# A change to a kernel

A Trainium2 kernel in raw Bass. Each change is traced through the code before it is run; then its result is given, and at the end why.

## The inputs

From the reference program:

~~~python
D_MODEL = 1024
BATCH = 1
SEQ = 256
DEPTH = 2
CHUNK = 64
N_A_LAYERS = DEPTH // 2
N_B_LAYERS = DEPTH - N_A_LAYERS
A_HEADS = 8
A_HEAD_K = 128
A_HEAD_V = 128
A_QK_WIDTH = A_HEADS * A_HEAD_K
A_V_WIDTH = A_HEADS * A_HEAD_V
A_CONV = 4
A_CONV_WIDTH = 2 * A_QK_WIDTH + A_V_WIDTH
A_IN_WIDTH = 2 * A_QK_WIDTH + 2 * A_V_WIDTH + 2 * A_HEADS
B_HEADS = 16
B_HEAD_DIM = 64
B_WIDTH = B_HEADS * B_HEAD_DIM
LEFT_CHUNKS = 8
BAND = (LEFT_CHUNKS + 1) * CHUNK
REL_CLIP = 256
FFN_DIM = 2816
FFN_CONV = 3
EPS = 1e-6
NEG_INF = -1e30
DEPTH_2 = 1
CTX_LEN = 256
GRID_W = 64
RET_HEADS = 4
RET_DK = 128
RET_DV = 128
RET_CHUNK = 128
RET_W = RET_HEADS * RET_DV
RET_SCALE = RET_DK ** -0.5
ATT_HEADS = 8
ATT_KV_HEADS = 2
ATT_GROUP = ATT_HEADS // ATT_KV_HEADS
ATT_HD = 64
ATT_W = ATT_HEADS * ATT_HD
ATT_SCALE = ATT_HD ** -0.5
Q_BLOCK = 128
MIX_W = RET_W + ATT_W
D_FF = 4 * D_MODEL
ROPE_BASE = 10000.0
RQ_OFF = 0
RK_OFF = RQ_OFF + RET_HEADS * RET_DK
RG_OFF = RV_OFF + RET_W
def setup_inputs(seed=0):
    out = dict(first_inputs(seed))
    for name, value in second_inputs(seed + 1).items():
        if name != "x":
            out[name + "_2"] = value
    return out
def setup_inputs(seed=0):
    import zlib
    import numpy as np
    out = dict(_drawn_inputs(seed))
    spreads = {}
    factors = {'a_out_norm': 4.377,
     'kv_norm': 8.0,
     'b_norm': 8.0,
     'b_rel_bias': 4.945,
     'f_norm': 2.922,
     'f_conv_b': 5.925,
     'final_norm': 2.784,
     'norm1_g_2': 8.0,
     'norm2_g_2': 8.0,
     'ret_gn_g_2': 8.0,
     'q_norm_g_2': 8.0,
     'k_norm_g_2': 8.0,
     'final_norm_g_2': 2.738}
    for name, (base, spread) in spreads.items():
        noise = np.random.default_rng([zlib.crc32(name.encode()), seed]).standard_normal(out[name].shape)
        drawn = base * np.exp(spread * noise) if base else spread * noise
        out[name] = jnp.asarray(drawn.astype(out[name].dtype))
    for name, factor in factors.items():
        out[name] = (out[name] * factor).astype(out[name].dtype)
    return out
~~~

## The kernel

This version passes the check below. Parts that the changes do not touch are left out, as marked.

~~~python
from contextlib import ExitStack, contextmanager
import numpy as np
import concourse.bass as bass
from concourse import mybir
F32 = mybir.dt.float32
F32R = mybir.dt.float32r
ALU = mybir.AluOpType
ACT = mybir.ActivationFunctionType
AX = mybir.AxisListType.X
P = 128
SEQ = 256
TT = SEQ // P
D = 1024
KD = D // P
# ... lines 15 to 30 left out
BLOCKS = {}
# ... lines 32 to 35 left out
    BLOCKS[_name] = (_n, _count)
# ... lines 37 to 52 left out
BANK = {}
_e = 0
for _name, (_b, _count) in BLOCKS.items():
    BANK[_name] = _e
# ... lines 57 to 59 left out
MOD_TILES = 48
# ... lines 61 to 67 left out
COLS = {}
# ... lines 69 to 89 left out
STAGED = {}
_s = 0
for _name in ("qkv", "wo_a", "up0", "wo_b", "up1", "wo_c", "ff1"):
    STAGED[_name] = _s
    _s += BLOCKS[_name][1]
STAT = {n: i for i, n in enumerate(("f0", "kv", "f1", "ctx", "x2", "n1", "n2", "fin"))}
TURN = {n: i for i, n in enumerate(("a", "f0", "kv", "f1", "ctx", "n1", "n2"))}
SCALED = {n: i for i, n in enumerate(("a", "f0", "kv", "q", "f1", "ctx", "n1", "n2"))}
GAINED = {n: i for i, n in enumerate(("a", "f0", "kv", "q", "f1", "n2"))}
SHIFTED = {n: i for i, n in enumerate(("ctx", "n1"))}
READY = {}
_c = 0
for _name in SCALED:
    READY[_name] = _c
    _c += 4
NORMED = {n: i for i, n in enumerate(("a", "ctx", "n1"))}
TAPS = {"qkv": 0, "up0": 24, "up1": 68}
GATES_AT = (4, 6, 7)
OUT_DONE = (3, 4, 6, 8)
OUT_UNITS = ((0, 1), (1, 1), (0, 0), (1, 0), (2, 1), (2, 0), (3, 1), (3, 0))
DOWN_TURN_BANKS = (4, 6, 5, 7)
RES = {"down0": 4, "down1": 8, "x2": 10, "ff2": 15, "fin": 16}
# ... lines 112 to 117 stand in the diff
LAST_TURN = {"f0": "wo_a", "f1": "wo_b"}
HALVES = (slice(0, 64), slice(64, 128))
DECAYS = (2, 3, 0, 1)
RET_BANKS = (0, 3, 0, 3)
RET_OUT = (2, 2, 2, 1)
ATT_PAIR = ((4, 5), (6, 7))
# ... lines 124 to 130 left out
class Steps:
    def __init__(self, eng, sem):
        self.eng, self.sem, self.n, self.base = eng, sem, 0, 0
# ... lines 134 to 142 left out
    def loop(self, i, turns, each):
# ... lines 144 to 148 left out
        self.n = first + turns * each
def turns(eng, count, body, steps=None, each=0, between=None, before_last=None):
    head = count % 4 or 4
    for j in range(head):
        body(0, j)
    if between:
        between()
    n = (count - head) // 4
    tail = 4 if n == 1 or before_last else 0
    n -= tail // 4
    if n > 0:
        with eng.Fori(0, n) as i:
            if steps is None:
                for j in range(4):
                    body(i, head + j)
            else:
                with steps.loop(i, n, 4 * each):
                    for j in range(4):
                        body(i, head + j)
    for j in range(count - tail, count) if count > head else ():
        if before_last and j == count - 1:
            before_last()
        body(0, j)
def one(m):
    return bass.ds(m, 1)
def build(nc, a, out):
    with ExitStack() as ctx:
        def sb(name, shape, dt=F32, where=ctx):
            return where.enter_context(nc.sbuf_tensor(name, shape, dt))
        def sem(name):
            return ctx.enter_context(nc.semaphore(name))
# ... lines 180 to 184 left out
        xH = sb("xH", [P, KD, SEQ], F32R)
        xL = sb("xL", [P, KD, SEQ], F32R)
# ... lines 187 to 190 left out
        stage = sb("stage", [P, 2, 2, SEQ])
# ... lines 192 to 194 left out
        modc = sb("modc", [P, MOD_TILES, 2])
# ... lines 196 to 204 left out
        rdiag, rcol = rd[:, 0], rd[:, 1]
# ... lines 206 to 210 left out
        def place(kib, *names):
            with ExitStack() as s:
                if kib:
                    sb(f"pad_{names[0][0]}", [P, int(kib * 256)], where=s)
                return [sb(*n, where=s) for n in names]
        xn, xv, qk_t, rv, sg, aqkv, cakv = place(
            0, ("xn", [P, TT, D]), ("xv", [P, KD, SEQ]), ("qk_t", [P, TT, D]), ("rv", [P, TT, 512]), ("sg", [P, TT, 512]),
            ("aqkv", [P, TT, 768]), ("cakv", [P, TT, 256]))
        akT, dec, st_r, st_a, st_p = place(
            40, ("akT", [P, 512]), ("dec", [P, 4, TT, RET_H]), ("st_r", [P, 4, 8]), ("st_a", [P, TT, 2, 12]), ("st_p", [P, 3, 4]))
        yL, = place(22.1875, ("yL", [P, KD, SEQ], F32R))
        yH, = place(47.9375, ("yH", [P, KD, SEQ], F32R))
        row_f1, = place(43.75, ("row_f1", [P, D]))
        ctx_in, _, xcH, xcL, xvc, wt, tb, rows_c = place(
# ... lines 225 to 227 left out
        ckv, aqn, asq = place(0, ("ckv", [P, TT, D]), ("aqn", [P, TT, 10, ATT_D]), ("asq", [P, 12, ATT_D]))
        aqT, = place(43.75, ("aqT", [P, 4, SEQ]))
        rope, = place(56, ("rope", [P, TT, D]))
        rqT, rkT, sT01, o_r, kcn, rt = place(
            64.1875, ("rqT", [P, RET_H, SEQ]), ("rkT", [P, RET_H, SEQ]), ("sT01", [P, 2, 512]), ("o_r", [P, TT, RET_H, P]),
            ("kcn", [P, TT, 2, ATT_D]), ("rt", [P, 4, 10, 32]))
        s_fb, = place(81.1875, ("s_fb", [P, 2, RET_H, P]))
        sT3, = place(86.1875, ("sT3", [P, 512]))
        sT = (sT01[:, 0], sT01[:, 1], rd[:].rearrange("p a n -> p (a n)"), sT3[:])
        ap_, = place(8, ("ap_", [P, 2, TT, 512]))
        apT = [x[:].rearrange("p a b n -> p (a b) n") for x in (stage, cv)]
# ... lines 239 to 244 stand in the diff
            sb("pad_m", [P, 2 * TT * D], where=s)
            baw = sb("baw", [P, KD, 16], where=s)
            baH = sb("baH", [P, KD, 16], F32R, where=s)
            baL = sb("baL", [P, KD, 16], F32R, where=s)
        with ExitStack() as s:
            tok = sb("tok", [P, TT, QKV_TILES, HK], where=s)
# ... lines 251 to 261 left out
        sel = stage[:].rearrange("p a b n -> p (a b n)")[:, 0:7 * P].rearrange("p (k n) -> p k n", k=7)
        q_sq_rows = tok[:, :, 0:8].rearrange("p t h n -> p h t n")
        P_ = feat[:, 16:24, :].rearrange("p a (b c) -> p (a b) c", b=2)
        modw2, = place(80.1875, ("modw2", [P, MOD_RING, D]))
# ... lines 266 to 281 left out
        ps = [ctx.enter_context(nc.psum_tensor(f"ps{b}", [P, 512], F32)) for b in range(8)]
# ... lines 283 to 298 left out
        unit_done = sem("unit_done")
        bank_free = sem("bank_free")
        unstaged = sem("unstaged")
# ... lines 302 to 310 left out
        val_dve = sem("val_dve")
        x_bank = sem("x_bank")
        r_dve = sem("r_dve")
        r_pe = sem("r_pe")
        r_done = sem("r_done")
        tap_done = sem("tap_done")
# ... lines 317 to 322 stand in the diff
        hf_done = sem("hf_done")
        win_done = sem("win_done")
        x_hi = sem("x_hi")
        x_ready = sem("x_ready")
        res_done = sem("res_done")
        act_s = sem("act_s")
# ... lines 329 to 418 left out
        def U(name):
            return 2 * BLOCKS[name][0]
# ... lines 421 to 430 left out
        r_order = ("up0", "k", "up1", "ff1")
# ... lines 432 to 437 left out
        def _(sp):
# ... lines 439 to 445 left out
            def feature_major(name, w, at):
                wk = w.rearrange("(k p) n -> p k n", p=P)
                def body(i, j):
# ... lines 449 to 451 left out
            def token_major(name, w, c0, order=None):
                wk = w.rearrange("(k p) n -> p k n", p=P)
                def body(i, j):
# ... lines 455 to 467 left out
            def rows_of(name, w):
                wk = w.rearrange("(k p) n -> k p n", p=P)
                def body(i, j):
# ... lines 471 to 496 left out
        def _(pe):
            mm = nc.tensor.matmul
            def three(o, l, r, first, last, check=False):
                mm(o, l[0], r[0], start=first, stop=False, skip_group_check=check)
                mm(o, l[0], r[1], start=False, stop=False, skip_group_check=check)
                return mm(o, l[1], r[0], start=False, stop=last, skip_group_check=check)
            def bank(name, i, j):
                e = BANK[name] + j
                if not (isinstance(i, int) and e < 4):
                    pe.wait_ge(bank_free, i * 4 + (e - 3))
                return ps[e % 4]
# ... lines 508 to 510 left out
            def row_scale(name):
                e = r_order.index(name)
                pe.wait_ge(bank_free, BANK[name])
                pe.wait_ge(r_dve, 2 * e + 2)
                mm(ps[(BANK[name] + 3) % 4][:, 0:SEQ], K_["ones"], rdiag[:], start=True, stop=True).then_inc(r_pe, 1)
            def first_block(b, name, x, n):
                if n == "a":
                    for f in range(2):
                        w = [y.rearrange("p (k n) -> p k n", k=KD) for y in w_unit(0, 8, U(name) + f)]
                        for k in range(KD):
                            if f == 0 and k % 2 == 0:
                                pe.wait_ge(x_ready, READY[n] + k // 2 + 1)
                            last = three(b[:, f * SEQ:(f + 1) * SEQ], [y[:, k] for y in w], [y[:, k] for y in x],
                                         k == 0, k == KD - 1)
                        last.then_inc(unit_done, 1)
                    return
                w = [[y.rearrange("p (k n) -> p k n", k=KD) for y in w_unit(0, 8, U(name) + f)] for f in range(2)]
                for k in range(KD):
                    if k == 3 and n in LAST_TURN:
                        pe.wait_ge(unstaged, STAGED[LAST_TURN[n]] + 4)
                        turn_pair(3, AUX + 3)
                    if k % 2 == 0:
                        pe.wait_ge(x_ready, READY[n] + k // 2 + 1)
                    for f in range(2):
                        last = three(b[:, f * SEQ:(f + 1) * SEQ], [y[:, k] for y in w[f]], [y[:, k] for y in x],
                                     k == 0 and f == 0, k == KD - 1, check=True)
                        if k == KD - 1:
                            last.then_inc(unit_done, 1)
            def feature_major(name, x, between=None, n=None, ahead_of=None, before_last=None):
                def body(i, j):
                    if ahead_of and isinstance(i, int):
                        ahead_of(j)
                    if name in r_order and j == 3:
                        pe.wait_ge(r_done, r_order.index(name) + 1)
# ... lines 545 to 547 left out
                    for f in range(2) if not (n and isinstance(i, int) and j == 0) else ():
# ... lines 549 to 552 left out
                        last.then_inc(unit_done, 1)
# ... lines 554 to 558 left out
            def token_half(b, i, c, x, g, s, t):
# ... lines 560 to 563 left out
                if t == TT - 1:
                    last.then_inc(unit_done, 1)
# ... lines 566 to 573 left out
            def token_major(name, x, after=None, needs=None, halves=(0, 1)):
                def body(i, j):
# ... lines 576 to 579 left out
            def last_products(count, acc):
# ... lines 581 to 596 left out
                for j in tiles:
                    product(ps[0][:, 0:256], j, 1, 768, j == tiles[0]).then_inc(unit_done, 1)
            def down(name, count, between=None):
                acc = [ps[AUX + 2 * t + c] for t in range(TT) for c in range(2)]
                def body(i, j):
# ... lines 602 to 604 left out
                    for t in range(TT):
                        for c in range(2):
                            if first and name == "ff2":
                                pe.wait_ge(bank_free, BANK["ff1"] + FF2_TILES // 2 - 3 + 2 * t + c)
                            done = three(acc[2 * t + c][:], [y[:, j % SPLIT, t * P:(t + 1) * P] for y in (aH, aL)],
                                         [y[:, c * 512:(c + 1) * 512] for y in w], first, last, check=True)
                    done.then_inc(unit_done, 1)
# ... lines 612 to 625 left out
                for t in range(TT):
                    for j in (count - 2, count - 1):
                        done = last_tiles(j, t, 1, w[j], j == count - 1)
                        if t == 1:
                            done.then_inc(unit_done, 1)
# ... lines 631 to 638 left out
            def turn_added(name, j):
                for b in {0: (), 1: (0,), 2: (1,), 3: (2,) if name in LAST_TURN.values() else (2, 3)}[j]:
                    pe.wait_ge(unstaged, STAGED[name] + b + 1)
# ... lines 642 to 650 left out
            def ready(n):
                pe.wait_ge(x_ready, READY[n] + 4)
            def gate_sums():
                pe.wait_ge(g_dve, 4)
                pe.wait_ge(bank_free, BANK["qkv"] + 9)
# ... lines 656 to 724 left out
            def delta_pe():
# ... lines 726 to 739 left out
                for e, l in enumerate(LEVELS):
# ... lines 741 to 749 left out
                    for g in range(4):
                        if e == 0 and g == 0:
                            pe.wait_ge(bank_free, BANK["z"] + 4)
# ... lines 753 to 808 left out
            def band_scores(i):
                pe.wait_ge(bank_free, BANK["q"] + i // 2 + 1)
# ... lines 811 to 826 left out
            def band_y(i):
                pe.wait_ge(bank_free, BANK["v"] + i // 2 + 1)
# ... lines 829 to 862 left out
            def ret_turn(part):
                pe.wait_ge(y_rows, part + 1)
                pe.wait_ge(m_od, 3 + part)
# ... lines 866 to 870 left out
            def win_pe(X, C):
                bw = BANK["win"]
                def weights(u, k):
                    return [y.rearrange("p (k n) -> p k n", k=k) for y in w_unit(0, 8, U("win") + u)]
# ... lines 875 to 977 left out
                for u in (0, 1):
                    pe.wait_ge(x_ready, READY["n1"] + 2 * u + 2)
                    narrow(3, u, X).then_inc(unit_done, 1)
                for u in (2, 3):
                    wide((0, 3), u, X, 1 if u == 2 else None).then_inc(unit_done, 1)
                for u in (4, 5):
                    wide((1, 2), u, C)
                    wide((0, 3), u, X).then_inc(unit_done, 1)
                for u in range(6, 10):
                    wide((1, 2), u, X, 3 if u == 6 else None).then_inc(unit_done, 1)
                for u in range(10, 14):
                    wide((0, 3), u, C, 5 if u == 10 else None)
                    wide((1, 2), u, X, 7 if u == 10 else None).then_inc(unit_done, 1)
# ... lines 991 to 995 left out
                wide((0, 3), 14, X, 9).then_inc(unit_done, 1)
                states()
                att_turn(0)
                wide((0, 3), 15, X).then_inc(unit_done, 1)
# ... lines 1000 to 1003 left out
                wide((0, 3), 16, X, rows=(1,)).then_inc(unit_done, 1)
# ... lines 1005 to 1007 left out
                wide((0, 3), 17, X).then_inc(unit_done, 1)
                pe.wait_ge(m_tact, 1)
                narrow(1, 18, X).then_inc(unit_done, 1)
                att_turn(1)
                narrow(1, 19, X).then_inc(unit_done, 1)
# ... lines 1013 to 1020 left out
                narrow(1, 20, X, (1,)).then_inc(unit_done, 1)
# ... lines 1022 to 1033 left out
                narrow(1, 21, X, (1,)).then_inc(unit_done, 1)
# ... lines 1035 to 1040 left out
            X, Y = [xH, xL], [yH, yL]
            X, Y = [xH, xL], [yH, yL]
# ... lines 1043 to 1067 left out
            feature_major("q", X)
            values_and_band([x2H, x2L])
            token_major("wo_b", X, lambda j: turn_added("wo_b", j), needs=last_band)
            feature_major("up1", Y, n="f1")
            def context_turned():
                pe.wait_ge(bank_free, BANK["win"])
                turn_rows("ctx", ctx_in, 0)
            down("down1", F_TILES, between=context_turned)
            ready("ctx")
            win_pe(X, [xcH, xcL])
            pe.wait_ge(m_od, RET_H)
            def mixer_out(x):
                b = {}
                for u, (j, s) in enumerate(OUT_UNITS):
# ... lines 1082 to 1085 left out
                    if s == 1:
                        b[j] = bank("wo_c", 0, j)
# ... lines 1088 to 1093 left out
                    if u in (4, 5, 7):
                        pair = (4, 5, 7).index(u)
                        pe.wait_ge(unstaged, STAGED["wo_c"] + pair + 1)
                        turn_pair(pair, AUX + pair)
            def shifted_up():
                def weights(i, c):
                    return [y.rearrange("p (k n) -> p k n", k=KD) for y in w_unit(i, 8, c)]
                def tile(o, w, k):
                    mm(o[:, 0:SEQ + 2], w[0][:, k], nH[:, k, 0:SEQ + 2], start=k == 0, stop=False, skip_group_check=True)
                    mm(o[:, 0:SEQ], w[0][:, k], nL[:, k], start=False, stop=False, skip_group_check=True)
# ... lines 1104 to 1109 stand in the diff
                    if isinstance(i, int) and j == 0:
                        w = [weights(i, U("ff1") + f) for f in range(2)]
                        for k in range(KD):
                            if k == 3:
                                pe.wait_ge(unstaged, STAGED["wo_c"] + 4)
                                turn_pair(3, AUX + 3)
                            if k % 2 == 0:
                                pe.wait_ge(x_ready, READY["n2"] + k // 2 + 1)
                            for f in range(2):
                                last = tile(o[f], w[f], k)
                                if k == KD - 1:
                                    last.then_inc(unit_done, 1)
                    else:
                        for f in range(2):
                            w = weights(i, U("ff1") + 2 * j + f)
                            for k in range(KD):
                                last = tile(o[f], w, k)
# ... lines 1127 to 1133 stand in the diff
        @block.scalar
        def _(act):
            st = Steps(act, act_s)
            fn = nc.scalar.activation
            def hi(i, per, c):
                if isinstance(i, int) and c >= UNITS:
                    return
                act.wait_ge(unit_in[c % RAW], i * (16 * per // RAW) + 16 * (c // RAW + 1))
                if not (isinstance(i, int) and c < SPLIT):
                    act.wait_ge(unit_done, i * per + (c - SPLIT + 1))
                fn(slot(wH, c), raw[:, c % RAW], ACT.Copy).then_inc(hi_done, 1)
            def ahead(i, c):
                hi(i, 8, c + SPLIT)
                hi(i, 8, c + SPLIT + 1)
            def blocks(name, evacuate, after=None):
                def body(i, j):
                    act.wait_ge(unit_done, i * 8 + (U(name) + 2 * j + 2))
                    evacuate(i, j, ps[(BANK[name] + j) % 4]).then_inc(bank_free, 1)
                    ahead(i, U(name) + 2 * j)
                    if after:
                        after(i, j)
                turns(act, BLOCKS[name][1], body)
            def turned_pair(n, turn, b, bank, gain, oH):
                act.wait_ge(x_ready, READY[n])
                act.wait_ge(turned, 4 * TURN[turn] + b + 1)
                for k in (2 * b, 2 * b + 1):
                    last = fn(oH[:, k], ps[bank][:, (k % 2) * SEQ:(k % 2 + 1) * SEQ], ACT.Identity, scale=gain(k))
                last.then_inc(x_bank, 1)
            def added(name, n, gain, after=None):
                def part(j):
                    act.wait_ge(unstaged, STAGED[name] + j + 1)
# ... lines 1165 to 1169 left out
                for j in range(4):
# ... lines 1171 to 1175 left out
                    act.wait_ge(unit_done, U(name) + 2 * j + 2)
                    act.wait_ge(unstaged, STAGED[name] + j - 1)
# ... lines 1178 to 1186 left out
            def projected(name):
                def part(j):
                    act.wait_ge(unstaged, STAGED[name] + j + 1)
# ... lines 1190 to 1196 left out
                for j in range(4):
# ... lines 1198 to 1202 left out
                    if j < 3:
                        act.wait_ge(unit_done, U(name) + OUT_DONE[j])
                        act.wait_ge(unstaged, STAGED[name] + j - 1)
# ... lines 1206 to 1216 left out
            def staging(name, func=ACT.Copy, after=None, before=None, before_last=None, unrolled=False):
                def body(i, j):
# ... lines 1219 to 1221 left out
                    act.wait_ge(unit_done, i * 8 + (U(name) + 2 * j + 2))
                    if not (isinstance(i, int) and n < 2):
                        act.wait_ge(unstaged, i * 4 + (n - 1))
                    b = ps[(BANK[name] + j) % 4]
                    fn(stage[:, n % 2].rearrange("p a b -> p (a b)"), b[:], func).then_inc(bank_free, 1)
# ... lines 1227 to 1236 left out
            def made(name, m):
                if name == "ff2":
                    act.wait_ge(unstaged, STAGED["ff1"] + m // 2 + 1)
# ... lines 1240 to 1247 left out
            def down(name, count, context=None):
                def part(i, j):
                    m = j + SPLIT
                    act.wait_ge(unit_done, i * 4 + (U(name) + j + 1))
                    fn(aH[:, m % SPLIT], act_a[:, one(i * 4 + m)].rearrange("p a n -> p (a n)"),
                       ACT.Copy).then_inc(a_hi, 1)
                def body(i, j):
# ... lines 1255 to 1271 left out
            def scaled(n, turn, gain, bias, oH, xv=xv, banks=(4, 5, 6, 7)):
                if READY[n]:
                    act.wait_ge(x_ready, READY[n])
# ... lines 1275 to 1319 left out
            def delta_front_act():
                def z(j):
                    act.wait_ge(unit_done, U("z") + 2 * j + 2)
# ... lines 1323 to 1355 left out
            def delta_act():
# ... lines 1357 to 1360 left out
                def banks(first, bank, o):
                    for hb in range(2):
                        act.wait_ge(scan_pe, first + hb)
                        cp(o(4 * hb), ps[bank + hb][:].rearrange("p (a b) -> p a b", a=4)).then_inc(scan_act, 1)
# ... lines 1365 to 1397 left out
            def band_hi(i):
                act.wait_ge(y_pe, BAND_Y + i + 1)
                cp(xH[:, i], ps[ATT_PAIR[i % 2][1]][:, 256:512]).then_inc(y_hi, 1)
            def values_and_band():
                def v_rows(j):
                    act.wait_ge(unit_done, U("v") + 2 * j + 2)
# ... lines 1404 to 1408 left out
                act.wait_ge(bank_free, BANK["v"])
# ... lines 1410 to 1424 left out
            def win_act():
# ... lines 1426 to 1431 left out
                def unit_filled(u):
                    act.wait_ge(unit_done, U("win") + u + 1)
                def out(bank, o):
                    cp(o, ps[bank][:]).then_inc(bank_free, 1)
                def out2(bank, o):
                    cp(o, ps[bank][:].rearrange("p (t n) -> p t n", t=TT)).then_inc(bank_free, 1)
# ... lines 1438 to 1467 left out
                def ret_turned(n, bank, o):
                    act.wait_ge(m_turn, n)
                    cp(o[:, 0:2].rearrange("p a b -> p (a b)"), ps[bank][:]).then_inc(m_tact, 1)
                junk = rope[:].rearrange("p t (n c) -> p (t n) c", c=P)
                def ret_stats(step):
                    if step == "sum":
                        act.wait_ge(m_od, 2)
                    else:
                        act.wait_ge(gn_dve, 1 if step == "square" else 2)
# ... lines 1477 to 1486 left out
                def ret_hi(part):
                    act.wait_ge(y_pe, RET_Y + part + 1)
                    n = DECAYS[2 * part]
                    cp(zH[:, n:n + 2].rearrange("p a b -> p (a b)"), ps[2 + part][:]).then_inc(y_hi, 1)
# ... lines 1491 to 1595 left out
            def silu_a(i, j):
                n = STAGED["qkv"] + j
                act.wait_ge(unstaged, i * 4 + (n + 1))
                fn(feat[:, bass.ds((i * 4 + j) * 2, 2)], cv[:, n % 2], ACT.Silu).then_inc(silu_done, 1)
            def input_block(j):
                b = ps[(BANK["qkv"] + j) % 4]
                hi(0, 8, U("qkv") + 2 * j + SPLIT)
                act.wait_ge(unit_done, U("qkv") + 2 * j + 2)
# ... lines 1604 to 1608 left out
                if j >= 2:
                    act.wait_ge(unstaged, j - 1)
                cp(stage[:, j % 2].rearrange("p a b -> p (a b)"), b[:]).then_inc(bank_free, 1)
# ... lines 1612 to 1625 left out
            def ffn(l):
# ... lines 1627 to 1631 left out
                def silu(i, j):
                    act.wait_ge(unstaged, i * 4 + (STAGED[up] + j + 1))
                    o = cv[:, (STAGED[up] + j) % 2, 0]
                    fn(o, o, ACT.Silu).then_inc(silu_done, 1)
                def body(i, j):
                    ahead(i, U(up) + 2 * j)
                    n, m = STAGED[up] + j, i * 4 + j
                    act.wait_ge(bank_free, i * 4 + (BANK[up] + j + 1))
                    if not (isinstance(i, int) and j < 2):
                        act.wait_ge(prod_done, i * 4 + (PRODS[down_] + j - 1))
                    for f in range(2):
                        c = m + f * F_TILES
                        fn(cv[:, n % 2, f], stage[:, n % 2, f], ACT.Identity,
                           scale=cols[:, one(COLS[wname][0] + (F_TAPS - 1) * 2 * F_TILES + c)],
                           bias=cols[:, one(COLS[f"f_bias{l}"][0] + c)]).then_inc(tap_done, 1)
# ... lines 1647 to 1650 left out
                down(down_, F_TILES, None if l == 0 else lambda: scaled(
                    "ctx", "ctx", lambda k: gs1[:, k, 1:2], lambda k: modc[:, k, 1:2], xcH, xvd, banks=(0, 1, 2, 3)))
            ffn(0)
            def part(c):
# ... lines 1655 to 1660 left out
            part(0)
            scaled("kv", "kv", lambda k: col("kv_norm", k), no, x2H, banks=DOWN_TURN_BANKS)
            part(1)
            for j in (2, 3):
                hi(0, 4, U("k") + j)
            scaled("q", "kv", lambda k: col("b_norm", k), no, xH, banks=DOWN_TURN_BANKS)
            for j in range(4):
                ahead(0, U("k") + 2 * j)
            act.wait_ge(pool_s, 1)
            st.put(fn(st_b[:, 0, 2, 0:1], mhalf[:, 0:1], ACT.Exp))
            for j in range(4):
                ahead(0, U("q") + 2 * j)
# ... lines 1673 to 1682 left out
                        if c == 1:
                            q.then_inc(sq_done, 1)
            two_norms(0)
            two_norms(1)
            for j in (2, 3):
                hi(0, 4, U("win") + j)
# ... lines 1689 to 1697 stand in the diff
                    last = fn(s, s, ACT.Relu, bias=shift_out[:, n % 2, f:f + 1])
                last.then_inc(relu_done, 1)
            turns(act, BLOCKS["ff1"][1], rectified, before_last=first_tiles("ff2"))
            down("ff2", FF2_TILES)
            for n, (t, k, c) in enumerate(((0, 0, slice(0, 512)), (1, 0, slice(0, 512)), (0, 1, slice(512, D)),
                                           (1, 1, slice(512, 768)), (1, 2, slice(768, D)))):
# ... lines 1704 to 1710 left out
            fn(hf[:, 0], hf[:, 0], ACT.Identity, scale=rstd[:, 0:1]).then_inc(fin_act, 1)
            act.wait_ge(fin_pool, 2)
            act.wait_ge(rstd_done, STAT["fin"] + 2)
            fn(hf[:, 1, 0:512], hf[:, 1, 0:512], ACT.Identity, scale=rstd[:, 1:2]).then_inc(fin_act, 1)
# ... lines 1715 to 1717 left out
        def _(pool):
# ... lines 1719 to 1749 left out
            def four_of(x):
                return x.unsqueeze(1).broadcast_to([x.shape[0], 4, x.shape[1]])
            ptt = nc.gpsimd.tensor_tensor
# ... lines 1753 to 1759 left out
            ptt(t8, x, x, ALU.mult).then_inc(pool_s, 1)
            pool.wait_ge(arg_dve, 4)
            pool.wait_ge(lo_done, U("z") + SPLIT - 1)
            for g in range(4):
                part = slice(4 * g, 4 * g + 4)
                ptt(AT[:, part], AT[:, part], four_of(cst[:, CONSTS["upT"][0]:CONSTS["upT"][0] + P]), ALU.add).then_inc(arg_pool, 1)
            for g in range(4):
                pool.wait_ge(m_dve, g + 1)
                o, i = (y[:, 4 * g:4 * g + 4].rearrange("p x (b j) -> p x b j", j=8) for y in (U_, T_))
                ptt(o, i, band8.unsqueeze(1).unsqueeze(3).broadcast_to([P, 4, 16, 8]), ALU.mult).then_inc(a8_pool, 1)
            pool.wait_ge(unstaged, 12)
            x = eye.rearrange("p (b k) -> p k b", k=8)[:, 1:8].unsqueeze(3).broadcast_to([P, 7, 16, 8])
            ptt(sel.rearrange("p k (b j) -> p k b j", j=8), x, x, ALU.mult).then_inc(sel_pool, 1)
# ... lines 1773 to 1776 left out
            ptt(vb, r32[:, 2, 16:32], beta, ALU.mult).then_inc(pool_s, 1)
# ... lines 1778 to 1781 left out
            for o, x in ((tok[:, 0, 16:24], vb[:, 0:8]), (tok[:, 1, 16:24], vb[:, 8:16])):
                ptt(o, o, wide(x, HK), ALU.mult).then_inc(scan_pool, 1)
            pool.wait_ge(bank_free, BANK["z"] + 4)
            pool.wait_ge(at_dve, 4)
            for t in range(TT):
                z = zs[:, t].rearrange("p (a b) -> p a b", a=8)
                ptt(z, z, rows_a[:, 0:128].unsqueeze(1).broadcast_to([P, 8, 128]), ALU.mult).then_inc(scan_pool, 1)
            mod_fetch(4)
            pool.wait_ge(tok_act, 6)
            ptt(tok[:, 0, 8:16], tok[:, 0, 8:16], wide(ke[:, 0:8], HK), ALU.mult).then_inc(scan_pool, 1)
# ... lines 1792 to 1797 left out
            pool.wait_ge(unstaged, STAGED["wo_a"] + 4)
# ... lines 1799 to 1832 left out
            pool.wait_ge(sg_act, 1)
            pool.wait_ge(tables_in, 32)
            for part in range(2):
                c = slice(DECAYS[2 * part] * P, (DECAYS[2 * part] + 2) * P)
                x = rows_c[:, c].unsqueeze(1).broadcast_to([P, TT, 2 * P])
                ptt(sg[:, :, c], sg[:, :, c], x, ALU.mult).then_inc(sg_pool, 1)
# ... lines 1839 to 1844 stand in the diff
            gate_load(1, gate1)
            pool.wait_ge(unstaged, STAGED["wo_c"] + 4)
            pool.dma_start(rows_f[:], a["rows_c"][:, 1664:2688].partition_broadcast(P).rearrange("p a n -> p (a n)")).then_inc(final_in, 16)
            pool.wait_ge(final_in, 16)
            for t in range(TT):
                pool.wait_ge(res_done, RES["x2"] + t + 1)
                ptt(hf[:, t, 0:512], h[:, t, 0:512], rows_f[:, 0:512], ALU.mult).then_inc(fin_pool, 1)
# ... lines 1852 to 1855 left out
        def _(dve):
# ... lines 1857 to 1859 left out
            stt = nc.vector.scalar_tensor_tensor
# ... lines 1861 to 1866 left out
            def rest(o, x, hi):
                return tt(o, x, hi.bitcast(F32), ALU.subtract)
# ... lines 1869 to 1873 left out
            def ahead(i, c):
                lo(i, 8, c + SPLIT)
                lo(i, 8, c + SPLIT + 1)
            def mod_sums(n):
                for _ in range(n):
# ... lines 1879 to 1885 left out
                    nc.vector.tensor_tensor_reduce(o, w, (gate1, gate2)[v][:], 1.0, 0.0, ALU.mult, ALU.add,
                                                   modc[:, m, v:v + 1]).then_inc(mod_used, 1)
            mod_at = [(m, v) for m in range(MOD_TILES) for v in range(mod_products(m))[::-1]]
            def blocks(name, before=None, each=0, before_last=None, after=None, between=None):
                def body(i, j):
# ... lines 1891 to 1896 left out
            def free(name, i, j):
                dve.wait_ge(bank_free, i * 4 + (BANK[name] + j + 1))
# ... lines 1899 to 1907 left out
            def turned_pair(n, b, bank, gain, oH, oL):
# ... lines 1909 to 1912 left out
                last.then_inc(x_ready, 1)
            def scaled(n, turn, gain, bias, oH, oL, xv=xv, banks=(4, 5, 6, 7)):
# ... lines 1915 to 1918 left out
                dve.wait_ge(x_ready, READY[n])
                e = SHIFTED[n]
                for b in range(4):
# ... lines 1922 to 1927 left out
                    rest(oL[:, 2 * b:2 * b + 2], xv[:, 2 * b:2 * b + 2], oH[:, 2 * b:2 * b + 2]).then_inc(x_ready, 1)
# ... lines 1929 to 1934 left out
            def down(name, count, context=None):
                def body(i, j):
# ... lines 1937 to 1957 left out
                for c in range(2):
                    for t in range(TT):
# ... lines 1960 to 1963 left out
                        else:
                            dve.wait_ge(unit_done, U(name) + count)
# ... lines 1966 to 1973 left out
            def residual(name, gate):
                for j in range(4):
# ... lines 1976 to 1980 left out
                    else:
                        dve.wait_ge(unit_done, U(name) + 8)
# ... lines 1983 to 1992 left out
                    tt(hc, hc, s, ALU.add).then_inc(unstaged, 1)
# ... lines 1994 to 2000 left out
            def added(name, n, gain, after=None):
                for j in range(4):
# ... lines 2003 to 2006 left out
                    tt(hc, hc, stage[:, (STAGED[name] + j) % 2], ALU.add).then_inc(unstaged, 1)
# ... lines 2008 to 2026 left out
            def row_scale(name):
                e = r_order.index(name)
                dve.wait_ge(r_pe, e + 1)
                nc.vector.tensor_copy(rcol[:], ps[(BANK[name] + 3) % 4][:, 0:SEQ]).then_inc(r_done, 1)
                dve.wait_ge(r_done, e + 1)
# ... lines 2032 to 2053 left out
            def gates_log(ba, v):
# ... lines 2055 to 2064 left out
                stt(v(10), v(1), -1.0, rep(sm[:, 14, 0:8], TT), ALU.mult, ALU.mult).then_inc(g_dve, 1)
# ... lines 2066 to 2068 left out
            def gate_sums():
                dve.wait_ge(g_sum, 1)
                st.do(nc.vector.tensor_copy(sm[:, 16, 0:16], ps[0][:, 0:16]))
                tt(sm[:, 18, 0:8], ps[0][:, 16:24], sm[:, 16, 0:8], ALU.subtract).then_inc(g_dve, 1)
                for g in range(4):
                    q4 = slice(4 * g, 4 * g + 4)
                    dve.wait_ge(row_pe, g + 1)
                    tt(AT[:, q4], four(ps[AUX + g][:]), bc(gc[:, q4], P), ALU.subtract).then_inc(diff_dve, 1)
                    dve.wait_ge(diff_dve, g + 1)
                    tt(U_[:, q4], rep(K_["low"], 4), AT[:, q4], ALU.subtract).then_inc(arg_dve, 1)
# ... lines 2079 to 2148 left out
            def delta():
# ... lines 2150 to 2196 left out
                stt(r32[:, 0, 0:8], r32[:, 0, 0:8], 1.0 / HK, q_floor[:, 0:8], ALU.mult, ALU.add).then_inc(pw_in, 1)
# ... lines 2198 to 2207 left out
                def low(t, groups):
                    for g in groups:
                        dve.wait_ge(y_hi, 2 * t + g + 1)
                        c = slice(t * P, (t + 1) * P)
                        rest(xL[:, 4 * g:4 * g + 4, c], four(ps[OUT_BANK[t][g]][:]), xH[:, 4 * g:4 * g + 4, c]).then_inc(y_ready, 1)
# ... lines 2213 to 2278 left out
            def win_dve():
# ... lines 2280 to 2383 left out
                def ret_turned(n, bank, o):
                    dve.wait_ge(m_turn, n)
                    nc.vector.tensor_copy(o[:, 2:4].rearrange("p a b -> p (a b)"), ps[bank][:]).then_inc(m_tdve, 1)
                def ret_weights(x):
# ... lines 2388 to 2390 left out
                    stt(sT[n], ps[RET_BANKS[x]][:], HK ** -0.5, sT[n], ALU.mult, ALU.mult).then_inc(m_sd, 1)
# ... lines 2392 to 2444 left out
                def ret_lo(part):
                    n = DECAYS[2 * part]
                    dve.wait_ge(y_hi, RET_Y + part + 1)
# ... lines 2448 to 2556 left out
            def modulation_rest():
                dve.wait_ge(mod_used, mod_before(40))
                tt(gate_cols[:, 0], modc[:, 16:24, 0], col("b_mod", 16, 8), ALU.add).then_inc(gate_dve, 1)
                st.do(tt(modc[:, 24:40, 0], modc[:, 24:40, 0], col("b_mod", 24, 16), ALU.add))
                st.put(stt(gs2[:], modc[:, 32:40, 0], 1.0, col("norm2", 0, 8), ALU.add, ALU.mult))
            def last_gate():
                dve.wait_ge(mod_used, mod_before(MOD_TILES))
                tt(gate_cols[:, 1], modc[:, 40:48, 0], col("b_mod", 40, 8), ALU.add).then_inc(gate_dve, 1)
            def convolve(j):
                marks = [0, 0]
                for d in range(1, A_TAPS):
                    for f in range(2):
# ... lines 2569 to 2575 left out
                        if d == A_TAPS - 1 and f == 1:
                            c.then_inc(unstaged, 1)
# ... lines 2578 to 2595 left out
            def ffn(l):
# ... lines 2597 to 2603 left out
                def body(i, j):
                    n, m = STAGED[up] + j, i * 4 + j
                    dve.wait_ge(unit_done, i * 8 + (U(up) + 2 * j + 2))
                    dve.wait_ge(unstaged, i * 4 + (n - 1))
# ... lines 2608 to 2610 left out
                    dve.wait_ge(bank_free, i * 4 + (BANK[up] + j + 1))
                    marks = [0, 0]
                    for d in range(1, F_TAPS):
                        for f in range(2):
# ... lines 2615 to 2621 left out
                            if d == F_TAPS - 1 and f == 1:
                                c.then_inc(unstaged, 1)
# ... lines 2624 to 2646 left out
            def key_tiles(i, j):
                dve.wait_ge(unit_done, U("k") + 2 * j + 2)
                tt(kT[:, 2 * j:2 * j + 2], ps[(BANK["k"] + j) % 4][:].rearrange("p (f n) -> p f n", f=2), rep(rcol[:], 2),
                   ALU.mult).then_inc(bank_free, 1)
            def query_tiles(i, j):
                dve.wait_ge(unit_done, U("q") + 2 * j + 2)
                if j == 0:
                    dve.wait_ge(bank_free, BANK["q"])
                stt(qT[:, 2 * j:2 * j + 2], ps[(BANK["q"] + j) % 4][:].rearrange("p (f n) -> p f n", f=2), BH ** -0.5,
                    rep(rcol[:], 2), ALU.mult, ALU.mult).then_inc(bank_free, 1)
            blocks("k", key_tiles, after=lambda j: query_pair(2 + j) if j < 2 else mod_sums(2))
            for j in range(BLOCKS["q"][1]):
                query_tiles(0, j)
                if j < 3:
                    ahead(0, U("q") + 2 * j)
# ... lines 2662 to 2668 left out
            st.put(stt(q4[:, 0], sqp[:, :, 0], EPS, sqp[:, :, 1], ALU.add, ALU.add))
            st.do(tt(q4[:, 1], sqf[:, :, 0], sqf[:, :, 1], ALU.add))
            stt(q4[:, 1], q4[:, 0], EPS, q4[:, 1], ALU.mult, ALU.add).then_inc(ms_done, 2)
# ... lines 2672 to 2676 left out
            scaled("n1", "n1", lambda k: gs1[:, k, 0:1], lambda k: modc[:, k, 0:1], xH, xL)
            win_dve()
            dve.wait_ge(res_done, RES["x2"])
            dve.wait_ge(gate_in, 16)
            residual("wo_c", gate2)
            lo(0, 8, U("wo_c") + 6 + SPLIT)
            turned_pair("n2", 3, AUX + 3, lambda k: gs2[:, k:k + 1], nH[:, :, 0:SEQ], nL)
            mean_square("n2", 4)
            lo(0, 8, U("wo_c") + 7 + SPLIT)
# ... lines 2686 to 2697 stand in the diff
                for f in range(2):
                    nc.vector.tensor_reduce(shift_out[:, n % 2, f:f + 1], b[f][:, SEQ:SEQ + 2], AX, ALU.add)
                for f in range(2):
                    last = tt(stage[:, n % 2, f], b[f][:, 0:SEQ], rcol[:], ALU.mult)
                last.then_inc(bank_free, 1)
# ... lines 2703 to 2708 stand in the diff
                def added(b, t, c0):
                    n = b.shape[1]
                    k = slice(c0 // P, (c0 + n) // P)
                    tmp = cv[:, 0, 0] if n == 256 else stage[:, t].rearrange("p a b -> p (a b)")
                    hc = h[:, t, c0:c0 + n]
                    st.do(tt(tmp.rearrange("p (a b) -> p a b", b=P), b.rearrange("p (a b) -> p a b", b=P),
                             by_tiles(gate)[:, k], ALU.mult))
# ... lines 2716 to 2727 left out
                stt(msq[:, 0:1], sqp[:, 0, 0:1], EPS, sqp[:, 0, 1:2], ALU.add, ALU.add).then_inc(ms_done, 1)
                dve.wait_ge(unit_done, U("ff2") + FF2_TILES)
# ... lines 2730 to 2732 left out
                weighted(0, slice(512, D)).then_inc(fin_rows, 1)
                dve.wait_ge(sq_done, 2 * STAT["fin"] + 2)
                st.do(stt(q4[:, 0, 1:2], sqp[:, 1, 0:1], EPS, sqp[:, 1, 1:2], ALU.add, ALU.add))
                dve.wait_ge(sq_done, 2 * STAT["fin"] + 3)
                tt(msq[:, 1:2], q4[:, 0, 1:2], sqp[:, 1, 2:3], ALU.add).then_inc(ms_done, 1)
                st.do(weighted(1, slice(512, D)))
# ... lines 2739 to 2798 left out
~~~

## The check

Each version is built for the chip and then run in the instruction-level simulator with its race detector on. The run must end, and the outputs must be finite and agree with the reference within bounds. A version can fail by a data race, a semaphore race, a deadlock, NaN or inf, wrong values, a read of memory that it has not written, or a refusal by the build. The simulator fills memory that was never written with NaN and refuses most reads of bytes that still belong to an earlier tile. The race detector takes semaphore waits and drains, with what follows from them, as order. Queue order serves between TensorE's matmuls and transposes, except in the row-tile case below; on another engine it does not order a compute instruction's write after an earlier compute instruction's read, whatever the distance. It also counts as data races, when nothing orders them, two engines on one PSUM bank and 32-partition quadrant, reads included; two matmuls from different row tiles of one tiling mode into one bank and quadrant; and two Pool instructions in which different Q7 cores both read or both write the same 16 partitions, the cores being counted from each operand's start partition. A wait on an engine's compute instruction covers its earlier compute instructions. Most reads of SBUF or PSUM bytes last written under another tensor's name are refused, padding included.

## Change 1, to the kernel above

~~~diff
--- before.py
+++ after.py
@@ -112,6 +112,7 @@
 PRODS = {"down0": 0, "down1": 22}
 ACTS = {"down0": 0, "down1": 22, "ff2": 44}
 AUX = 4
+SHIFTED_UP = 4
 TOK_HEAD = [(16, 0), (20, 0), (16, 1), (20, 1), (8, 0), (12, 0)]
 TOK_BANK = (4, 5, 6, 7, 1, 2)
 OUT_BANK = ((2, 3), (6, 7))
@@ -239,6 +240,7 @@
         hf, = place(16, ("hf", [P, TT, D]))
         xvd, = place(48, ("xvd", [P, KD, SEQ]))
         nH, nL, shift_out = place(56.1875, ("nH", [P, KD, 320], F32R), ("nL", [P, KD, SEQ], F32R), ("shift_out", [P, 2, 2]))
+        mt, = place(47.9375, ("mt", [P, KD, SEQ]))
         zL, = place(0, ("zL", [P, KD, SEQ], F32R))
         zH = yH
         with ExitStack() as s:
@@ -317,6 +319,10 @@
         half_done = sem("half_done")
         shift_hi = sem("shift_hi")
         relu_done = sem("relu_done")
+        mt_sum = sem("mt_sum")
+        mt_rows = sem("mt_rows")
+        mt_hi = sem("mt_hi")
+        mt_ready = sem("mt_ready")
         fin_rows = sem("fin_rows")
         fin_act = sem("fin_act")
         fin_pool = sem("fin_pool")
@@ -1104,6 +1110,9 @@
                     return mm(o[:, 0:SEQ + 2], w[1][:, k], nH[:, k, 0:SEQ + 2], start=False, stop=k == KD - 1,
                               skip_group_check=True)
                 def body(i, j):
+                    if j >= SHIFTED_UP:
+                        modulated(i, j)
+                        return
                     if j == 3:
                         pe.wait_ge(r_done, r_order.index("ff1") + 1)
                     o = (bank("ff1", i, j), ps[AUX + (BANK["ff1"] + j) % 4])
@@ -1127,7 +1136,15 @@
                             last.then_inc(unit_done, 1)
                     if isinstance(i, int) and j == 1:
                         row_scale("ff1")
-                turns(pe, BLOCKS["ff1"][1], body)
+                def modulated(i, j):
+                    b = bank("ff1", i, j)
+                    for f in range(2):
+                        w = weights(i, U("ff1") + 2 * j + f)
+                        for k in range(KD):
+                            last = three(b[:, f * SEQ:(f + 1) * SEQ], [y[:, k] for y in w], [y[:, k] for y in X],
+                                         k == 0, k == KD - 1)
+                        last.then_inc(unit_done, 1)
+                turns(pe, BLOCKS["ff1"][1], body, between=lambda: pe.wait_ge(mt_ready, 2))
             mixer_out([zH, zL])
             shifted_up()
             down("ff2", FF2_TILES)
@@ -1689,9 +1706,24 @@
             scaled("n1", "n1", lambda k: gs1[:, k, 0:1], lambda k: modc[:, k, 0:1], xH)
             win_act()
             projected("wo_c")
+            def modulated_hi():
+                for part in range(2):
+                    act.wait_ge(mt_rows, part + 1)
+                    for k in range(4 * part, 4 * part + 4):
+                        last = fn(xH[:, k], mt[:, k], ACT.Identity, bias=modc[:, 24 + k, 0:1])
+                    last.then_inc(mt_hi, 1)
             def rectified(i, j):
+                n = STAGED["ff1"] + j
+                if j >= SHIFTED_UP:
+                    act.wait_ge(unit_done, i * 8 + (U("ff1") + 2 * j + 2))
+                    act.wait_ge(unstaged, i * 4 + (n - 1))
+                    fn(stage[:, n % 2].rearrange("p a b -> p (a b)"), ps[(BANK["ff1"] + j) % 4][:],
+                       ACT.Relu).then_inc(bank_free, 1)
+                    ahead(i, U("ff1") + 2 * j)
+                    return
                 ahead(i, U("ff1") + 2 * j)
-                n = STAGED["ff1"] + j
+                if j == 2:
+                    modulated_hi()
                 act.wait_ge(bank_free, i * 4 + (BANK["ff1"] + j + 1))
                 for f in range(2):
                     s = stage[:, n % 2, f]
@@ -1839,6 +1871,15 @@
             pool.wait_ge(pw_in, 8)
             inverse_root(st_r[:, 3, 4:8], st_r[:, 2, 4:8]).then_inc(pw_out, 1)
             norm("n2")
+            for part in range(2):
+                c = slice(4 * part, 4 * part + 4)
+                pool.wait_ge(x_ready, READY["n2"] + 2 * part + 2)
+                ptt(mt[:, c], nH[:, c, 0:SEQ].bitcast(F32), nL[:, c].bitcast(F32), ALU.add).then_inc(mt_sum, 1)
+            pool.wait_ge(r_done, r_order.index("ff1") + 1)
+            for part in range(2):
+                c = slice(4 * part, 4 * part + 4)
+                pool.wait_ge(mt_sum, part + 1)
+                ptt(mt[:, c], mt[:, c], four_of(rcol), ALU.mult).then_inc(mt_rows, 1)
             pool.wait_ge(m_o, RET_H)
             mod_fetch(64, MOD_TILES)
             gate_store(1)
@@ -2686,12 +2727,25 @@
             scale_diagonal("n2")
             ahead(0, U("ff1"))
             row_scale("ff1")
+            def modulated_lo():
+                for part in range(2):
+                    dve.wait_ge(mt_hi, part + 1)
+                    for k in range(4 * part, 4 * part + 4):
+                        last = stt(xL[:, k], mt[:, k], modc[:, 24 + k, 0:1], xH[:, k].bitcast(F32), ALU.add, ALU.subtract)
+                    last.then_inc(mt_ready, 1)
             def square(i, j):
-                dve.wait_ge(relu_done, i * 4 + (j + 1))
+                if j < SHIFTED_UP:
+                    dve.wait_ge(relu_done, j + 1)
+                if j >= SHIFTED_UP - 1:
+                    dve.wait_ge(bank_free, i * 4 + (BANK["ff1"] + j + 1))
                 s = stage[:, (STAGED["ff1"] + j) % 2]
                 tt(act_a[:, bass.ds((i * 4 + j) * 2, 2)], s, s, ALU.mult).then_inc(unstaged, 1)
             def up_scaled(i, j):
                 n = STAGED["ff1"] + j
+                if j >= SHIFTED_UP:
+                    ahead(i, U("ff1") + 2 * j)
+                    square(i, j - 1)
+                    return
                 dve.wait_ge(unit_done, i * 8 + (U("ff1") + 2 * j + 2))
                 dve.wait_ge(unstaged, i * 4 + (n - 1))
                 b = [ps[x + (BANK["ff1"] + j) % 4] for x in (0, AUX)]
@@ -2703,6 +2757,8 @@
                 if not (isinstance(i, int) and j == 0):
                     ahead(i, U("ff1") + 2 * j)
                     square(i, j - 1)
+                if j == 2:
+                    modulated_lo()
             turns(dve, BLOCKS["ff1"][1], up_scaled, st, 0, before_last=first_tiles("ff2"))
             square(0, BLOCKS["ff1"][1] - 1)
             def last_sums(gate):
~~~

### Trace

1. The hunks in order.
   - `SHIFTED_UP = 4`: constant.
   - `mt`: SBUF, 8*256*4 = 8192 bytes, 47.9375 to 55.9375 KiB of the overlay region.
   - Semaphores `mt_sum`, `mt_rows`, `mt_hi`, `mt_ready`.
   - PE: blocks with `j >= 4` of ff1 go to `modulated`, with operands `X = [xH, xL]`, one bank of 0 to 3, and a wait for `mt_ready` 2 between head and loop.
   - ACT: `modulated_hi` writes `xH` at j == 2; blocks from 4 on do Relu from PSUM to `stage` and raise `bank_free`.
   - Pool: builds `mt` from `nH`, `nL`, `rcol`.
   - DVE: `modulated_lo` writes `xL`; `square` waits differently; `up_scaled` skips its scaling from block 4 on.

2. Arithmetic. The head computes Relu(r * (w.n) + w.shift), with shift taken through the extra `nH` columns. The new path forms n = `nH + nL`, multiplies by `rcol`, then adds `modc[:, 24+k, 0]`. `modulation_rest` uses columns 32 to 39 for the scale `gs2`, so 24 to 31 are the shift. `xH` is n*r + shift rounded to F32R, and `xL` is (mt + shift) - xH. So w.(xH + xL) equals the old pre-activation and plain Relu suffices. The values agree.

3. `mt` memory. `yH`, which is `zH`, is at the same 47.9375 KiB and `mixer_out([zH, zL])` reads it. Can Pool write while PE still reads? `x_ready` READY["n2"]+2 alone would not forbid it, since pair 1 is turned at u == 5 and units 6 and 7 follow. But Pool first runs `norm("n2")`, which takes the mean square that DVE finishes after `residual("wo_c", gate2)`; that contains `dve.wait_ge(unit_done, U(name) + 8)`. The body of `norm` is left out, but a norm must have its mean square. All eight units are then complete.

4. Other tenants. `nH` starts at 56.1875, above 55.9375; `hf` ends at 24; `row_f1` ends at 47.75. `act_a` is written through ff1 and its place is left out. If it sat in this region at s, its first 22 KiB during up1 must avoid `yL` (22.1875 to 30.1875) and `yH` (47.9375 to 55.9375), both read then. For its 32 KiB to touch `mt` without that, s would be at least 30.1875 and at most 25.9375. No such s exists. The place of `rows_f`, loaded later by Pool, is not printed.

5. Pool instructions. `ptt(mt[:, c], nH..., nL..., ADD)` has SBUF operands of [128, 4, 256] from partition 0, so each core stays on its own 16 partitions. `nH` is written by ACT and `nL` by DVE; the DVE subtraction that reads `nH` raises `x_ready`, so the wait covers both. The in-place multiply waits `mt_sum` part+1; the Trainium skill says consecutive Pool instructions are no barrier, and this wait supplies one. `rcol` is the DVE copy that raises `r_done`; the wait for 4 matches index 3 plus 1. `four_of(rcol)` gives [P, 4, 256]. Every byte of `mt` is written under its own name before a read.

6. Does the new Pool wait stall something DVE needs before that copy? Between `mean_square("n2", 4)` and `row_scale("ff1")` the DVE lines are `lo`, `scale_diagonal`, `ahead`, `row_scale`. Pool's part in these is the norm, already issued. PE's own `row_scale` comes after block 1, with no dependence on `mt`. No cycle.

7. `xH` and `xL`. Their last readers are the win units, all issued on PE before wo_c; Pool's `r_done` wait follows PE's later `row_scale` matmul, then `mt_rows` and `mt_hi` carry that order to ACT and DVE. `modc` was written by DVE before `r_done`, so ACT's bias is ordered. DVE waits `mt_hi` before reading `xH`; PE waits `mt_ready` 2, which carries ACT's writes too.

8. Loop counts. 4096/256 gives 16 blocks. PE: head 0 to 3, `between`, then three loop trips of j = 4..7. ACT and DVE have `before_last`: head, two trips (blocks 4 to 11), then j = 12..15 unrolled. Every non-head j is at least 4.

9. Head progress. ACT block 2 does `ahead` first, then waits `mt_rows`. DVE block 2 scales, does `ahead`, `square(0, 1)` (needing `relu_done` 2 from ACT block 1), then waits `mt_hi` 2, raised before ACT's Relu of block 2. ACT continues since `bank_free` BANK+3 was already raised. Block 3 on DVE needs `unstaged` for square 1, already issued. No cycle here.

10. In ff1 `bank_free` now has two raisers. DVE raises BANK+1 to BANK+4. ACT's block 3 waits for BANK+4 before its block 4 can raise BANK+5, so no wait can be met by a mixed order. PE at block 4 waits i*4+(e-3) = BANK+1, the old reader of that bank. Block 8 (i=1, j=4) waits BANK+5, the ACT Relu of block 4. At the end, ff2 waits BANK+13 to BANK+16, raised by blocks 12 to 15; all readers of 0 to 7 are then done.

11. Two groups in one bank: f = 0 stops before f = 1 starts. The second start clears bits over the bank, but the Trainium skill says data stays, and f = 0 no longer accumulates. Each half is 256 columns, 512 in total: one bank.

12. `stage`. ACT block 4 waits `unstaged` n-1, which is square 2, the last reader of that slot. DVE `square(i, 3)` at i = 0 waits `relu_done` 4 and BANK+4; at i = 1 the index is block 7 and the wait BANK+8 is ACT's Relu of block 7. The constant `relu_done` 4 remains true. Block 12 squares 11 behind BANK+12; the last call squares 15 behind BANK+16. Is the Relu ordered before the read? The increment is on that Relu itself.

13. ACT from block 4 on does `ahead` after Relu. DVE's block j `ahead` needs those hi copies; ACT's block j needs, besides `unit_done`, square j-2, in DVE block j-1. The dependence descends in j and ends in the head. `unit_done` still rises twice per block, so weight slots keep their counts.

14. The riskiest new access is Pool's write of `mt` over `zH`, closed by `norm("n2")` behind `unit_done` U+8. The unseen places of late buffers remain the residue. No fault follows from the printed lines; the forecast is that the version passes.

Verdict before the run: it passes the check (chance of passing: 80 in 100).

### Result

The version passed the check. It also gave the right result on a Trainium2 chip.

## Why change 1 passed

A near version deadlocked:

~~~text
DeadlockException: Deadlock detected!
simulate(): machine quiescent with 41 timeline(s) still parked — deadlock:
  core 0 I-11369: parked on SemWait { wait: SyncWait { sync_type: semaphore, id: 119, ant_name: Some("lo_done"), wait_mode: sem_ge_reg, wait_value: None, wait_reg: Some("SP_tmp_652") }, receive_overhead_ns: 0 }
  core 0 I-11474: parked on SemWait { wait: SyncWait { sync_type: semaphore, id: 140, ant_name: Some("relu_done"), wait_mode: sem_ge_reg, wait_value: None, wait_reg: Some("DVE_tmp_11035") }, receive_overhead_ns: 11 }
[cut]
~~~

From that version to this one:

~~~diff
--- before.py
+++ after.py
@@ -2736,6 +2736,6 @@
             def square(i, j):
                 if j < SHIFTED_UP:
-                    dve.wait_ge(relu_done, i * 4 + (j + 1))
-                else:
+                    dve.wait_ge(relu_done, j + 1)
+                if j >= SHIFTED_UP - 1:
                     dve.wait_ge(bank_free, i * 4 + (BANK["ff1"] + j + 1))
                 s = stage[:, (STAGED["ff1"] + j) % 2]
~~~

The place most easily broken is `square` in the loop of `up_scaled`. It is called with j - 1, so at loop j = 4 it squares a block with index 3. In trip i = 0 that is block 3, which ACT's head path finishes with `relu_done`. In trip i = 1 it is block 7, where ACT takes the new branch and raises `bank_free`, not `relu_done`.

From the code, `relu_done` therefore reaches 4 and stays there. The near version waited `i * 4 + (j + 1)`, which is 8 at i = 1. Its `else` also gave index 3 no `bank_free` wait. The message fits: DVE is parked on `relu_done` with a register-held value (`DVE_tmp_11035`), and SP on `lo_done`, likely because DVE stopped making its low parts. The values themselves are not printed.

The passing lines are `dve.wait_ge(relu_done, j + 1)`, which asks for 4 on each trip, and `if j >= SHIFTED_UP - 1:`, which adds `bank_free` at `i * 4 + (BANK["ff1"] + j + 1)`. At i = 1 that is `BANK["ff1"]` + 8, raised by the Relu that wrote `stage` for block 7. At i = 0 the `relu_done` wait orders the read of block 3.

The trace in hindsight. Step 12 decided it: it took index 3 in both trips, as block 3 and as block 7, and found `relu_done` 4 and `BANK["ff1"]` + 8, the two waits that stand where the near version waited for an unreachable `relu_done` 8. Step 8's counts agree with `turns`: 16 blocks, three loop trips on PE, two on ACT and DVE with blocks 12 to 15 unrolled.

Step 3 rested on the left-out body of `norm`, and step 4 on the unprinted place and size of `act_a`. `rows_f` was also open. The simulator pass found no race or stale read there, and the chip run gave the right result.

To carry over. When a change moves some loop blocks to another completion semaphore, check a consumer that runs one block behind: its first index in the loop is a head block on trip 0 and a new-path block on later trips, so its wait target must be reachable on both.
